# A change to a kernel

A Trainium2 kernel in Tile. Each change is traced through the code before it is run; then its result is given, and at the end why.

## The inputs

From the reference program:

~~~python
D_MODEL = 1024
BATCH = 1
SEQ = 512
DEPTH = 2
N_MIXERS = 2
N_A = (DEPTH + 1) // 2
N_B = DEPTH // 2
SSM_EXPAND = 2
D_INNER = SSM_EXPAND * D_MODEL
SSM_HEAD_DIM = 64
SSM_HEADS = D_INNER // SSM_HEAD_DIM
SSM_GROUPS = 8
SSM_HPG = SSM_HEADS // SSM_GROUPS
SSM_STATE = 128
CONV_K = 4
CONV_DIM = D_INNER + 2 * SSM_GROUPS * SSM_STATE
SSM_IN_DIM = D_INNER + CONV_DIM + SSM_HEADS
NORM_GROUP = D_INNER // SSM_GROUPS
CHUNK = 128
DT_MIN = 0.001
DT_MAX = 0.1
MLA_HEADS = 16
Q_LORA = 384
KV_LORA = 256
QK_NOPE = 64
QK_ROPE = 32
V_DIM = 64
QK_DIM = QK_NOPE + QK_ROPE
MLA_IN_DIM = Q_LORA + KV_LORA + QK_ROPE
ROPE_THETA = 10000.0
Q_BLOCK = 128
D_FF = 2816
EPS = 1e-6
DEPTH_2 = 1
HEAD_DIM = 64
BLOCK = 128
SWA_Q_HEADS = 8
SWA_KV_HEADS = 2
SWA_GROUP = SWA_Q_HEADS // SWA_KV_HEADS
WINDOW = 128
SWA_WIDTH = SWA_Q_HEADS * HEAD_DIM
KV_WIDTH = SWA_KV_HEADS * HEAD_DIM
LRU_WIDTH = D_MODEL // 4
LRU_BLOCKS = 8
LRU_BLOCK_W = LRU_WIDTH // LRU_BLOCKS
CONV_WIDTH = 4
LRU_C = 8.0
def setup_inputs(seed=0):
    out = dict(first_inputs(seed))
    for name, value in second_inputs(seed + 1).items():
        if name != "x":
            out[name + "_2"] = value
    return out
def setup_inputs(seed=0):
    import zlib
    import numpy as np
    out = dict(_drawn_inputs(seed))
    spreads = {}
    factors = {'mla_q_a_norm': 5.921,
     'mla_kv_a_norm': 3.462,
     'mla_q_norm': 5.507,
     'mla_k_norm': 5.454,
     'lru_ba_2': 64.0,
     'lru_bx_2': 50.66,
     'b_router_group_2': 18.292,
     'b_router_expert_2': 53.933,
     'norm_ffn_2': 2.84,
     'sinks_2': 3.836,
     'conv_b_2': 5.262}
    for name, (base, spread) in spreads.items():
        noise = np.random.default_rng([zlib.crc32(name.encode()), seed]).standard_normal(out[name].shape)
        drawn = base * np.exp(spread * noise) if base else spread * noise
        out[name] = jnp.asarray(drawn.astype(out[name].dtype))
    for name, factor in factors.items():
        out[name] = (out[name] * factor).astype(out[name].dtype)
    return out
~~~

## The kernel

This version passes the check below. Parts that the changes do not touch are left out, as marked.

~~~python
import numpy as np
from contextlib import ExitStack
import concourse.bass as bass
import concourse.tile as tile
from concourse import bacc, bass_utils, mybir
F32 = mybir.dt.float32
PE = mybir.EngineType.PE
F32R = mybir.dt.float32r
BF16 = mybir.dt.bfloat16
I32 = mybir.dt.int32
U32 = mybir.dt.uint32
AF = mybir.ActivationFunctionType
ALU = mybir.AluOpType
AX = mybir.AxisListType
PSUM = bass.MemoryType.PSUM
P = 128
S = 512
NT = S // P
D = 1024
DB = D // P
# ... lines 21 to 27 left out
def blk(i, n=P):
    return slice(i * n, (i + 1) * n)
# ... lines 30 to 34 left out
def col_unit(w):
    k = w.shape[0] // P
    return w.reshape(k, P, w.shape[1]).transpose(1, 0, 2).reshape(P, -1)
def row_units(w):
    return [col_unit(w[k:k + 2 * P, blk(dq, 512)]) for dq in range(2) for k in range(0, w.shape[0], 2 * P)]
def ffn_units(wg, wu, wd, parts=FF_HALVES):
    units = []
# ... lines 42 to 47 left out
def ssm_units(w_in, w_out):
    zdt = np.concatenate([w_in[:, :256], w_in[:, 6144:6176]], axis=1)
    units = [col_unit(zdt[blk(k, 512)]) for k in range(2)]
# ... lines 51 to 58 left out
class Stream:
# ... lines 60 to 88 left out
    def next(self, width, eng=None, pieces=1):
        raw = self.load(width)
        wh = self.pool.tile([P, max(width, 1024)], F32R, tag="wh", name="wh")
        wl = self.pool.tile([P, max(width, 1024)], F32R, tag="wl", name="wl")
        for i in range(pieces):
            c = blk(i, width // pieces)
            self.K.split(wh[:, c], wl[:, c], raw[:, c], eng)
        return wh, wl
class Kern:
# ... lines 98 to 102 left out
        self.ps = ep(name="ps", bufs=4, space=PSUM)
# ... lines 104 to 111 left out
    def pool(self, ctx, name, bufs=1, side=None):
        return ctx.enter_context(self.tc.tile_pool(name=name, bufs=bufs, reuse_waits="tile", side=side))
# ... lines 114 to 123 left out
        return self.ps.tile([P, S], F32, tag="ps", name=name)
# ... lines 125 to 145 left out
        for _ in range(3):
# ... lines 147 to 150 left out
    def rstd_cols(self, ssq, n, ps=None):
        nc, pool = self.nc, self.nrm
        ps = (ps or self.psum)("ps_ssq")
# ... lines 154 to 163 left out
        ps = (ps or self.psum)("ps_rb")
# ... lines 165 to 191 left out
    def ffn(self, x, wcols, st, bg=None):
        nc = self.nc
        with ExitStack() as ctx:
# ... lines 195 to 205 left out
            def hidden(pg, pu):
# ... lines 207 to 211 left out
                hh = act.tile([P, S], F32R, tag="ah", name="hh")
# ... lines 213 to 215 left out
            for f0, f1 in FF_HALVES:
                hs = []
# ... lines 218 to 231 left out
    def row_matmul(self, hs, st, evac, last=2):
        for _ in self.row_steps(len(hs), hs, st, evac, last):
            pass
    def row_steps(self, n, hs, st, evac, last=2):
# ... lines 236 to 256 left out
    def ssm(self, x, wcols, st, V, R):
        nc, C = self.nc, self.consts
        with ExitStack() as ctx:
            ctx.enter_context(self.tc.manual_schedule(engines={PE}))
            gtp = self.pool(ctx, "sgt", 16)
            gts, hs = [], []
            out = self.row_steps(16, hs, st, lambda d, p: nc.vector.tensor_add(x[d], x[d], p))
            def part(pool, b, hi, lo):
                hh = pool.tile([P, S], F32R, tag=hi, name="ghi")
# ... lines 266 to 284 left out
    def ssm_groups(self, ctx, gtp, gts, x, wcols, st, V, R):
        nc, C = self.nc, self.consts
        t1 = self.pool(ctx, "st1", 1)
        t2 = self.pool(ctx, "st2", 2)
# ... lines 289 to 298 left out
        def product(ps):
# ... lines 300 to 342 left out
        for _ in scan:
            yield
    def ssm_tables(self, t1, E, pz):
        nc, R, r = self.nc, E["R"], E["r"]
# ... lines 347 to 361 left out
    def ssm_decay(self, t1, E):
        nc, C, dta = self.nc, self.consts, E["dta"]
        W = NT * SH
        pa, pz, pt, pr = self.psum("pa"), self.psum("pz"), self.psum("pt"), self.psum("pr")
# ... lines 366 to 372 left out
        def perm(a):
# ... lines 374 to 381 left out
    def ssm_scan(self, g, t1, t2, gtp, gts, E):
        nc, C, V, R = self.nc, self.consts, E["V"], E["R"]
# ... lines 384 to 387 left out
        G = []
        for h in range(4):
# ... lines 390 to 392 left out
            nc.tensor.matmul(pR.rearrange("p (a b) -> p a b", b=P), C["identb"],
                             C["late"].unsqueeze(1).to_broadcast([P, NT, P]), start=False, stop=True)
            G.append(t1.tile([P, NT, P], F32, tag=f"G{h}", name=f"G{h}"))
# ... lines 396 to 487 left out
        T = lambda s: pool.tile([P, n], F32, tag=f"{tag}_{s}", name=f"{tag}_{s}")
        e, z, q, o = T("e"), T("z"), T("q"), T("o")
        nc.scalar.activation(e, v, AF.Abs)
        nc.scalar.activation(e, e, AF.Exp, scale=-1.0)
# ... lines 492 to 501 left out
MH, QD, HG = 16, 96, 4
def mla_units(w_in, w_q, w_kv, w_out):
    kv, cq = w_in[:, 384:], w_in[:, :384]
    units = [col_unit(cq[blk(k, 256)]) for k in range(4)]
# ... lines 506 to 511 left out
    nc, C = self.nc, self.consts
    with ExitStack() as ctx:
        per = self.pool(ctx, "mper", 1)
# ... lines 515 to 522 left out
        t2 = self.pool(ctx, "mt2", 2)
# ... lines 524 to 530 left out
    T = lambda n: pool.tile([P, NT, 16], F32, name=n)
# ... lines 532 to 549 left out
    T = lambda k: pool.tile([P, NT, n, 16], F32, tag=f"{tag}{k}", name=f"{tag}{k}")
# ... lines 551 to 569 left out
def mla_proj(self, t0, t1, t2, x, wcols, st, V, R, cs, qr, kn, v, ks):
    nc, C = self.nc, self.consts
# ... lines 572 to 576 left out
    parts = ((0, 384, (2, 2, 2, 2), ((0, 384),)), (384, 288, (3, 3, 2), ((384, 640), (640, 672))))
    rs = []
    cT = [None] * 5
    def latents(b0, b1):
        for b in range(b0, b1):
# ... lines 582 to 584 left out
            hh = self.xw.tile([P, S], F32R, tag=f"xh{b}", name=f"cth{b}")
# ... lines 586 to 615 left out
    def queries():
        for n in range(4):
# ... lines 618 to 637 left out
            nc.gpsimd.tensor_mul(qr[:, :, hd, :64], qr[:, :, hd, :64],
                                 hr[:, 0].unsqueeze(3).to_broadcast([P, NT, HG, 64]))
            yield
            self.rope(t1, qr[:, :, hd, 64:], qr[:, :, hd, 64:], qg, hr[:, 1], HG, "qro")
            yield
    queries = queries()
    for _ in range(4):
        next(queries)
    with self.tc.issue_after(last.ins if hasattr(last, "ins") else last):
        for _ in range(4):
            next(queries)
    for _ in range(4):
        next(queries)
    latents(3, 5)
    krp = t1.tile([P, NT, 32], F32, name="krp")
    self.rope(t1, krp.unsqueeze(2), prj[:, :, 640:].unsqueeze(2), kg, rs[1][:, 1].unsqueeze(2), 1, "kro")
# ... lines 654 to 656 left out
    for k in ks:
        nc.scalar.copy(k[64:], pk[:32])
    hs = t1.tile([P, 4, NT, HG], F32, name="hs")
    for n in range(4):
        pp = [self.pacc("ps_kv") for _ in range(NT)]
        w = st.next(1024)
# ... lines 663 to 667 left out
        for c in range(NT):
            pv = pp[c].rearrange("p (h d) -> p h d", d=P)
            nc.vector.tensor_copy(kn[:, c, hd], pv[:, :, :64])
            nc.scalar.copy(v[:, c, hd], pv[:, :, 64:])
        sk = t2.tile([P, NT, HG, 64], F32, tag="hsq", name="hsk")
        nc.scalar.square(sk, kn[:, :, hd])
        nc.vector.reduce_sum(hs[:, n], sk, axis=AX.X)
        nc.vector.tensor_scalar(hs[:, n], hs[:, n], 1.0 / 64, EPS, op0=ALU.mult, op1=ALU.add)
        kr = self.rsqrt(t2, hs[:, n].rearrange("p a b -> p (a b)"), NT * HG, "hk").rearrange("p (a b) -> p a b", a=NT)
        nc.gpsimd.tensor_mul(kn[:, :, hd], kn[:, :, hd], kr.unsqueeze(3).to_broadcast([P, NT, HG, 64]))
    return queries
def mla_attend(self, t2, t3, V, qr, kn, v, ks, gain, q, x, st):
    nc, C = self.nc, self.consts
    B, hs = {}, []
    def heads(h):
# ... lines 683 to 692 left out
        mx = t2.tile([P, NT], F32, tag="mx", name="mx")
        sm = t2.tile([P, NT], F32, tag="sm", name="sm")
        B[h] = dict(qT=qT, kT=kT, mx=mx, sm=sm)
    def scores(h, i):
        t, n = B[h], (i + 1) * P
        ps = self.pacc("ps_s")
        nc.tensor.matmul(ps[:, :n], t["qT"][:, blk(i)], t["kT"][:, :n], start=True, stop=False)
        nc.tensor.matmul(ps[:, blk(i)], C["identb"], C["causal"], start=False, stop=True)
        nc.vector.reduce_max(t["mx"][:, i:i + 1], ps[:, :n], axis=AX.X, negate=True)
        half = "a" if i < 2 else "b"
        pr = t3.tile([P, 256 if i < 2 else S], F32, tag="pr" + half, name="pr" + half)
        nc.scalar.activation(pr[:, :n], ps[:, :n], AF.Exp, bias=t["mx"][:, i:i + 1], accum_out=t["sm"][:, i:i + 1])
        t["pr", i] = pr
    def turn(h, i):
        t, n = B[h], (i + 1) * P
        pt = self.psum("ps_pT")
        for j in range(i + 1):
            nc.tensor.transpose(pt[:, blk(j)], t["pr", i][:, blk(j)], C["ident"])
        half = "a" if i < 2 else "b"
        pT = t3.tile([P, 256 if i < 2 else S], F32, tag="pT" + half, name="pT" + half)
        if i % 2:
            nc.scalar.copy(pT[:, :n], pt[:, :n])
        else:
            nc.vector.tensor_copy(pT[:, :n], pt[:, :n])
        t["pT", i] = pT
    def values(h, i):
        t = B[h]
        if i == 0:
            t["po"] = self.psum("ps_o")
        for j in range(i + 1):
            nc.tensor.matmul(t["po"][:, blk(i, 64)], t["pT", i][:, blk(j)], v[:, j, h], start=j == 0, stop=j == i)
# ... lines 724 to 726 left out
        nc.vector.reciprocal(ri, t["sm"])
# ... lines 728 to 730 left out
        nc.vector.tensor_mul(ob[:, :, h % 2], t["po"][:, :NT * 64].rearrange("p (a b) -> p a b", b=64),
                             ri.unsqueeze(2).to_broadcast([P, NT, 64]))
        del B[h]
    def turn_out(b):
# ... lines 735 to 737 left out
        hh = self.xw.tile([P, S], F32R, tag=f"xh{(b + 5) % 8}", name=f"oh{b}")
        hl = self.xw.tile([P, S], F32R, tag=f"xl{(b + 5) % 8}", name=f"ol{b}")
        self.split(hh, hl, p)
        hs.append((hh, hl))
    out = self.row_steps(8, hs, st, lambda d, p: nc.vector.tensor_add(x[d], x[d], p))
    N = MH * NT
    heads(0)
    for j in range(N + 6):
        h, i = divmod(j, NT)
        if j < N:
            scores(h, i)
        if i == 1 and h + 1 < MH:
            heads(h + 1)
        if 2 <= j < N + 2:
            turn(*divmod(j - 2, NT))
        if 3 <= j < N + 3:
            values(*divmod(j - 3, NT))
        if j % 8 == 5 and j > 8:
            turn_out(j // 8 - 1)
        next(q, None)
        if j >= N - 1 and j < N + 5:
            next(out)
    for _ in out:
        pass
for f in (mla, rope_tables, rope, rope_gains, mla_proj, mla_attend):
    setattr(Kern, f.__name__, f)
QPERM = (0, 4, 1, 5, 2, 6, 3, 7)
NE = 16
def hybrid_units(w_in, w_out):
    qa = np.concatenate([w_in[:, blk(h, 64)] for h in QPERM], axis=1)
    cols = lambda o: w_in[:, o:o + P]
# ... lines 769 to 775 stand in the diff
    for e in range(NE + 1):
        if e < NE:
            w = np.concatenate([wg[e], wu[e]], axis=1)
            units += [col_unit(w[blk(k, 256)]) for k in range(4)]
        if e > 0:
            units += [wd[e - 1, blk(k)] for k in range(2)]
    return units
def modulation(self, V):
    nc, C = self.nc, self.consts
# ... lines 785 to 793 left out
    yield
    for j in range(6):
        acc = pool.tile([P, D], F32, tag="macc", name="macc", bufs=1)
        for k in range(DB):
            w = pool.tile([P, D], F32, tag="mraw", name="mraw", bufs=2)
# ... lines 799 to 803 left out
            yield
# ... lines 805 to 810 left out
        if j > 1:
            row = pool.tile([1, D], F32, tag="mrow", name="mrow", bufs=1)
# ... lines 813 to 817 left out
            if j == 4:
                gain = pool.tile([1, D], F32, tag="macc", name="mgain", bufs=1)
# ... lines 820 to 822 left out
        yield
def modulated(self, x, gain, shift, scale, T):
    nc, pool, C = self.nc, self.nrm, self.consts
    ssq = pool.tile([P, S], F32, tag="ssq", name="ssq")
    for d in range(DB):
        if d == 0:
            nc.scalar.square(ssq, x[d])
        else:
            sq = pool.tile([P, S], F32, tag="sq", name="sq", bufs=2)
            nc.scalar.square(sq, x[d])
            nc.vector.tensor_add(ssq, ssq, sq)
    g = T.hx.tile([P, DB], F32, tag="gmod", name="gmod")
    nc.vector.scalar_tensor_tensor(g, scale, 1.0, gain, op0=ALU.add, op1=ALU.mult)
    def turn(q, copy):
        for c in range(NT):
# ... lines 838 to 840 left out
            copy(T.x[:, c, blk(q, 512)], p)
    turn(0, nc.scalar.copy)
    r = self.rstd_cols(ssq, D, self.pacc)
    turn(1, nc.scalar.copy)
    dg = pool.tile([P, NT, P], F32, tag="sq", name="dg", bufs=2)
# ... lines 846 to 850 left out
    for d in range(DB):
        h = pool.tile([P, S], F32, tag="sq", name="hm", bufs=2)
        nc.vector.tensor_mul(h, x[d], rb)
        nc.scalar.activation(h, h, AF.Identity, scale=g[:, d:d + 1], bias=shift[:, d:d + 1])
# ... lines 855 to 857 left out
        out.append((hi, lo))
    return out
def hybrid(self, ctx_out, x, st, V, R, T):
    nc, C, m = self.nc, self.consts, self.mod
    with ExitStack() as ctx:
        ctx.enter_context(self.tc.manual_schedule(engines={PE}))
        self.route_start(T, V, R)
        T.hx = self.pool(ctx, "hx")
        T.x = T.hx.tile([P, NT, D], F32, name="xtok")
        first = [st.next(1024) for _ in range(3)]
        h = self.modulated(x, V["norm_mix"], m[:, 0:8], m[:, 8:16], T)
        with ExitStack() as c1:
            hs, w, rest = self.hybrid_mix(ctx, c1, first, h, st, V, R, T)
        self.hybrid_out(ctx, hs, w, rest, T)
def hybrid_mix(self, ctx, c1, first, h, st, V, R, T):
    nc, C = self.nc, self.consts
# ... lines 874 to 877 left out
    nc.scalar.dma_start(gate, self.modrow[0:1].to_broadcast([P, D]))
    qk = {}
    def product(ps):
        w = st.next(1024)
        p = ps("ps_in")
        for k in range(DB):
            self.mm3(p, (w[0][:, blk(k)], w[1][:, blk(k)]), h[k], k == 0, k == DB - 1)
            if k == 3:
                yield
        return p
    def whole(gen):
        while True:
            try:
                next(gen)
# ... lines 892 to 899 left out
    pp = [self.pacc("ps_q") for _ in first]
# ... lines 901 to 903 left out
    pp.append(whole(product(self.pacc)))
    qa = []
    for b, p in enumerate(pp):
        t = swp.tile([P, S], F32, name=f"qa{b}")
        nc.scalar.mul(t, p, 0.125)
        qa.append(t)
    ka = swp.tile([P, S], F32, name="ka")
    nc.scalar.copy(ka, whole(product(self.psum)))
    vt = fxp.tile([P, NT, 388], F32, name="vt")
    pv = [self.pacc("ps_v") for _ in range(NT)]
    for u in range(4):
        w = st.next(776)
        for k in range(2):
            for c in range(NT):
                self.mm3(pv[c][:, :388], (h[2 * u + k][0][:, blk(c)], h[2 * u + k][1][:, blk(c)]),
                         (w[0][:, blk(k, 388)], w[1][:, blk(k, 388)]), u + k == 0, u == 3 and k == 1)
    for c in range(NT):
        nc.scalar.copy(vt[:, c], pv[c][:, :388])
    ya = swp.tile([P, NT, 512], F32, name="ya")
    yc = T.hx.tile([P, NT, 256], F32, name="yc")
    hs = [None] * DB
    F = {}
    def parts(b):
        hs[b] = tuple(self.xw.tile([P, S], F32R, tag=f"x{n}{b}", name=f"y{n}{b}") for n in "hl")
# ... lines 928 to 941 stand in the diff
            nc.tensor.transpose(p[:, blk(c)], ya[:, c, blk(b)], C["ident"])
        self.split(*parts(b), p)
    ra = T.hx.tile([P, NT], F32, name="ass")
    rc = T.hx.tile([P, NT], F32, name="css")
    def done_a(i):
        nc.scalar.activation(att.tile([P, S], F32, tag="pr", name="asq"), ya[:, i], AF.Square, accum_out=ra[:, i:i + 1])
# ... lines 948 to 952 left out
    def done_c(i):
        s = rc[:, i:i + 1]
        nc.scalar.activation(att.tile([P, S], F32, tag="pr", name="csq")[:, :256], yc[:, i], AF.Square, accum_out=s)
# ... lines 956 to 958 left out
    def turn_c(i):
        p = self.psum("ps_yT")
        for b in range(2):
            nc.tensor.transpose(p[:, blk(b)], yc[:, i, blk(b)], C["ident"])
        for b in range(2):
            self.split(hs[6 + b][0][:, blk(i)], hs[6 + b][1][:, blk(i)], p[:, blk(b)])
    w = []
    def out_weights():
        swc.close()
        how = self.pool(ctx, "how", 3, side="right")
        for k in range(DB):
            raw = st.load(1024)
            if k < 6:
                pool = how if k > 2 else self.wp
                hi = pool.tile([P, 1024], F32R, tag="wh", name="oh")
                lo = pool.tile([P, 1024], F32R, tag="wl", name="ol")
                hl = [(hi[:, blk(q, 512)], lo[:, blk(q, 512)]) for q in range(2)]
            else:
                hl = [[self.xp.tile([P, 512], F32R, tag=f"x{4 * k - 24 + 2 * q + i}", name="ox") for i in range(2)]
                      for q in range(2)]
            nc.gpsimd.tensor_mul(raw, raw, gate)
            for q in range(2):
                self.scaled_split(*hl[q], raw[:, blk(q, 512)], V["out_gain"][:, k:k + 1])
            w.append(hl)
    units = self.swa_units(att, sml, qa, ka, vt, ab, R, ya, done_a)
    na = len(units)
# ... lines 985 to 995 stand in the diff
        if 2 <= j < n + 2:
# ... lines 997 to 1009 stand in the diff
    B = {}
    def unit(i, tt, j):
        n = P if i == 0 else 2 * P
        k0, nb = (i + 1) * P - n, n // P
        q0 = 4 * j + 2 * tt
        hh = slice(q0, q0 + 2)
        U = {}
        def scores():
            if q0 == 0:
                B[i] = {k: sml.tile([P, 8], F32, tag="a" + k, name="a" + k) for k in ("mx", "sm", "es")}
            b = B[i]
            ps = self.pacc("ps_s")
            rr = blk(j, 64)
            pv = ps[:, :2 * n].rearrange("p (a b) -> p a b", a=2)
            nc.tensor.matmul(pv, C["identb"], ab[:, hh, 256 - n:], start=True, stop=False)
            for t in range(2):
                nc.tensor.matmul(pv[:, t], qa[2 * tt + t][rr, blk(i)], ka[rr, k0:k0 + n], start=False, stop=t == 1)
            nc.vector.reduce_max(b["mx"][:, hh], pv, axis=AX.X)
            nc.vector.tensor_max(b["mx"][:, hh], b["mx"][:, hh], R["sinks"][:, hh])
            nc.vector.tensor_scalar(b["mx"][:, hh], b["mx"][:, hh], -1.0, None, op0=ALU.mult)
            U["pr"] = att.tile([P, S], F32, tag="pr", name="pr")
            for t in range(2):
                nc.scalar.activation(U["pr"][:, t * n:t * n + n], pv[:, t], AF.Exp, bias=b["mx"][:, q0 + t:q0 + t + 1],
                                     accum_out=b["sm"][:, q0 + t:q0 + t + 1])
        def turn():
            pt = self.psum("ps_pT")
            for a in range(2 * nb):
                nc.tensor.transpose(pt[:, blk(a)], U["pr"][:, blk(a)], C["ident"])
            U["pT"] = att.tile([P, S], F32, tag="pT", name="pT")
            (nc.scalar.copy if j else nc.vector.tensor_copy)(U["pT"][:, :2 * n], pt[:, :2 * n])
        def values():
            b = B[i]
            if q0 == 0:
                b["po"] = self.psum("ps_o")
            for t in range(2):
                for a in range(nb):
                    nc.tensor.matmul(b["po"][:, blk(q0 + t, 64)], U["pT"][:, blk(t * nb + a)],
                                     vt[:, i + 1 - nb + a, blk(j, 64)], start=a == 0, stop=a == nb - 1)
            if q0 < 6:
                return
            nc.vector.tensor_add(b["es"], b["mx"], R["sinks"])
            nc.scalar.activation(b["es"], b["es"], AF.Exp)
            nc.vector.tensor_add(b["sm"], b["sm"], b["es"])
            nc.vector.reciprocal(b["sm"], b["sm"])
            nc.vector.tensor_mul(y[:, i].rearrange("p (a b) -> p a b", b=64),
# ... lines 1055 to 1061 stand in the diff
    v = pool.tile([P, NT, 4], F32, name="foxv")
    nc.vector.tensor_add(v, vt[:, :, 384:], R["fox_bf"].unsqueeze(1).to_broadcast([P, NT, 4]))
    nc.vector.tensor_scalar(v, v, -1.0, None, op0=ALU.mult)
    sp = self.softplus(pool, v.rearrange("p a b -> p (a b)"), 4 * NT, "fx").rearrange("p (a b) -> p a b", b=4)
    F["R"] = rhs = pool.tile([P, S], F32R, name="foxr")
    base = pool.tile([P, S], F32, name="foxb")
# ... lines 1068 to 1072 left out
    F["L"] = [pool.tile([P, S], F32R, name=f"foxl{h}") for h in range(4)]
    def finish():
        pr = self.psum("ps_cumT")
        for c in range(NT):
            for k in range(c + 1):
                nc.tensor.matmul(pr[:4, blk(c)], sp[:, k], C["tri"] if k == c else C["ones"], start=k == 0, stop=k == c)
        nc.scalar.copy(rhs[:4], pr[:4])
        nc.vector.tensor_sub(rhs[32:36], pr[:4], rhs[:4].bitcast(F32))
        for a, b in ((64, 0), (96, 32)):
            nc.vector.tensor_scalar(base[a:a + 4], rhs[b:b + 4].bitcast(F32), -1.0, None, op0=ALU.mult)
        for h in range(4):
            nc.gpsimd.tensor_scalar(F["L"][h], base, C["sel"][:, h:h + 1].bitcast(F32), None, op0=ALU.mult)
    return finish
# ... lines 1086 to 1130 stand in the diff
    nc.scalar.dma_start(bd, self.aps["lru_w"])
    small = lambda n, w=2: pool.tile([P, w], F32, tag=n, name=n)
    hb, nl, s4 = small("lru_hb", 4), small("lru_nl"), small("lru_s4")
    nc.vector.tensor_scalar(hb, V["lru_b"], 0.5, None, op0=ALU.mult)
    nc.vector.tensor_scalar(nl, V["lru_lam"], -1.0, None, op0=ALU.mult)
    sp = self.softplus(pool, nl, 2, "lsp")
# ... lines 1137 to 1139 left out
    for b in range(2):
        xc = T(0)
        p = yield from product(self.pacc)
        w = lambda k: V["lru_conv_w"][:, 2 * k + b:2 * k + b + 1]
        nc.scalar.activation(xc, p, AF.Identity, scale=w(3), bias=V["lru_conv_b"][:, b:b + 1])
        for k in (2, 1, 0):
            s = 3 - k
            nc.vector.scalar_tensor_tensor(xc[:, s:], p[:, :S - s], w(k), xc[:, s:], op0=ALU.mult, op1=ALU.add)
        yield
# ... lines 1149 to 1159 stand in the diff
            pg = self.pacc("ps_gate")
            nc.tensor.matmul(pg, bd[:, 2 * q + b], xc, start=True, stop=True)
            t = T(1 + q)
            nc.scalar.activation(t, pg, AF.Tanh, scale=0.5, bias=hb[:, 2 * q + b:2 * q + b + 1])
            g.append(t)
        nc.vector.tensor_scalar(g[0], g[0], 1.0, s4[:, b:b + 1], op0=ALU.add, op1=ALU.mult)
        a = T(3)
        nc.scalar.activation(a, g[0], AF.Exp, scale=-1.0)
# ... lines 1168 to 1173 left out
        nc.vector.scalar_tensor_tensor(u, u, 0.5, g[1], op0=ALU.mult, op1=ALU.mult)
        if b == 0:
            nc.scalar.square(ssq, u)
        else:
            q = self.nrm.tile([P, S], F32, tag="sq", name="lsq", bufs=2)
            nc.scalar.square(q, u)
# ... lines 1180 to 1186 stand in the diff
    yield
    rb = self.to_rows(self.xp, r, "x0")
    for b in range(2):
        nc.vector.tensor_mul(out[b], out[b], rb)
        self.split(*parts(4 + b), out[b])
    yield
def hybrid_out(self, ctx, hs, w, rest, T):
    nc, C = self.nc, self.consts
# ... lines 1195 to 1197 left out
    t2 = self.pool(ctx, "ho2", 2)
    shift, gain = rows.tile([P, D], F32, name="shift_f"), rows.tile([P, D], F32, name="gain_f")
    nc.scalar.dma_start(shift, self.modrow[1:2].to_broadcast([P, D]))
    nc.scalar.dma_start(gain, self.modrow[2:3].to_broadcast([P, D]))
    ss, hx, xT, r = {}, {}, {}, {}
    def out(c, q):
        p = self.pacc("ps_out")
        for k in range(DB):
            self.mm3(p, (hs[k][0][:, blk(c)], hs[k][1][:, blk(c)]), w[k][q], k == 0, k == DB - 1)
            if k == 3:
                yield
        cols = blk(q, 512)
        xq = T.x[:, c, cols]
        nc.vector.tensor_add(xq, xq, p)
        if q == 0:
            ss[c] = t2.tile([P, 2], F32, tag="oss", name="oss")
            hx[c] = t2.tile([P, D], F32, tag="oh", name="oh")
        nc.scalar.activation(t1.tile([P, 512], F32, tag="osq", name="osq"), xq, AF.Square, accum_out=ss[c][:, q:q + 1])
        nc.gpsimd.tensor_mul(hx[c][:, cols], xq, gain[:, cols])
# ... lines 1217 to 1222 left out
    def turn(c, q):
# ... lines 1224 to 1227 left out
        T.turned = nc.scalar.copy(t, p).ins
    def route(c):
        h = hx.pop(c)
# ... lines 1231 to 1235 left out
        L = t2.tile([P, 20], F32, tag="oL", name="oL")
        nc.vector.scalar_tensor_tensor(L, p[:, :20], r[c], T.rc, op0=ALU.mult, op1=ALU.add)
        return self.route_chunk(t2, c, L, T)
    def go(gen):
        for _ in gen:
            pass
    for c in reversed(range(NT)):
        first = c == NT - 1
        o = out(c, 0)
        next(o)
        if not first:
            turn(c + 1, 1)
# ... lines 1248 to 1253 left out
        next(o)
        turn(c, 0)
        go(o)
    turn(0, 1)
    weights = route(0)
    self.route_ranks(T)
    T.found = self.route_token(T.pool, T, 0)
# ... lines 1261 to 1271 left out
def token_rstd(self, pool, x):
# ... lines 1273 to 1275 left out
    nc.scalar.activation(sq, x, AF.Square, accum_out=ss)
    nc.vector.tensor_scalar(ss, ss, 1.0 / D, EPS, op0=ALU.mult, op1=ALU.add)
    return self.rsqrt(pool, ss, 1, "tr")
def route_start(self, T, V, R):
    nc, C = self.nc, self.consts
    tile_ = T.pool.tile
    T.h = self.dram.tile([S, D], F32, name="expert_in")
    T.mask = tile_([P, NT, NE], BF16, name="emask")
    T.weight = tile_([P, NT, NE], F32, name="eweight")
    C["onesb"] = tile_([P, P], BF16, name="onesb")
    nc.gpsimd.memset(C["onesb"], 1.0)
    T.gate_f = tile_([P, D], F32, name="gate_f")
    nc.scalar.dma_start(T.gate_f, self.modrow[3:4].to_broadcast([P, D]))
    wr = tile_([P, DB, 20], F32, name="wr")
    nc.scalar.dma_start(wr, self.aps["w_router"])
    ps = self.psum("ps_rc")
    for k in range(DB):
        nc.tensor.matmul(ps[:, :20], self.mod[:, 16 + k:17 + k].to_broadcast([P, P]), wr[:, k],
                         start=k == 0, stop=k == DB - 1)
    T.rc = tile_([P, 20], F32, name="rc")
    nc.vector.tensor_add(T.rc, ps[:, :20], R["b_router"])
    gc = tile_([P, DB], F32, name="gain_c")
    nc.vector.scalar_tensor_tensor(gc, self.mod[:, 24:32], 1.0, V["norm_ffn"], op0=ALU.add, op1=ALU.mult)
    T.wg = tile_([P, DB, 20], F32, name="wg")
    nc.vector.tensor_mul(T.wg, wr, gc.unsqueeze(2).to_broadcast([P, DB, 20]))
    T.place = tile_([P, NT, NE, 2], BF16, name="eplace")
# ... lines 1302 to 1308 stand in the diff
def route_chunk(self, pool, c, L, T):
    nc, C = self.nc, self.consts
    t = lambda n, w=1: pool.tile([P, w], F32, tag="r" + n, name="r" + n)
    def top(src, tag, n):
        mx, oh, k = t(tag + "m"), t(tag + "o", n), t(tag + "k")
        nc.vector.reduce_max(mx, src, axis=AX.X)
        nc.vector.scalar_tensor_tensor(oh, src, mx, C["order"][:, 16 - n:], op0=ALU.is_ge, op1=ALU.mult)
        nc.vector.reduce_max(k, oh, axis=AX.X)
        nc.vector.tensor_scalar(oh, oh, k, None, op0=ALU.is_equal)
        return mx, oh
    gm, go = top(L[:, :4], "g", 4)
# ... lines 1320 to 1323 left out
    nc.vector.tensor_tensor(v(E), v(L[:, 4:]), off.unsqueeze(2).to_broadcast([P, 4, 4]), op=ALU.add)
# ... lines 1325 to 1328 left out
    def weights():
        nm, e, gp = t("nm"), t("ge", 4), t("gp")
        nc.vector.tensor_scalar(nm, gm, -1.0, None, op0=ALU.mult)
        nc.scalar.activation(e, L[:, :4], AF.Exp, bias=nm, accum_out=gp)
        p2, w1 = t("p2"), t("w1")
        nc.vector.tensor_sub(p2, m2, m1)
        nc.scalar.activation(p2, p2, AF.Exp)
# ... lines 1336 to 1343 left out
def route_ranks(self, T):
    nc, C = self.nc, self.consts
    tile_ = T.pool.tile
    ps = self.psum("ps_rank")
    for c in reversed(range(NT)):
        for k in reversed(range(c + 1)):
            nc.tensor.matmul(ps[:, blk(c, NE)], C["before"] if k == c else C["onesb"], T.mask[:, k],
                             start=k == c, stop=k == 0)
    for c in reversed(range(NT)):
        nc.tensor.matmul(ps[:, blk(NT, NE)], C["onesb"], T.mask[:, c], start=c == NT - 1, stop=c == 0)
    rank = tile_([P, NT, NE], F32, name="erank")
    pv = ps[:, :NT * NE].rearrange("p (a b) -> p a b", b=NE)
    nc.vector.scalar_tensor_tensor(rank, pv, 1.0, T.mask, op0=ALU.add, op1=ALU.mult)
    T.rank = rank
    T.count = ps
def route_most(self, T):
    nc = self.nc
    most = T.pool.tile([P, 1], F32, name="most")
    nc.vector.reduce_max(most, T.count[:, blk(NT, NE)], axis=AX.X)
    T.most = T.pool.tile([P, 1], I32, name="most_i")
    nc.vector.tensor_copy(T.most, most)
def route_table(self, T):
    nc = self.nc
    rest = T.pool.tile([P, NT, NE], F32, name="erest")
    nc.vector.tensor_copy(T.parts[:, :, :, 0], T.weight)
    nc.vector.tensor_sub(rest, T.weight, T.parts[:, :, :, 0])
    nc.vector.tensor_copy(T.parts[:, :, :, 1], rest)
    nc.vector.tensor_sub(rest, rest, T.parts[:, :, :, 1])
# ... lines 1372 to 1383 stand in the diff
    nc.vector.tensor_add(tok, tok, ps[:, 0:1])
# ... lines 1385 to 1394 stand in the diff
    res = self.pool(ctx, "eres", side="right")
    a = res.tile([P, NT, D], F32, name="x_out")
    nf = res.tile([P, D], F32, name="norm_final")
    nc.scalar.dma_start(nf, self.aps["gain_rows"][:, blk(1, D)].to_broadcast([P, D]))
    with ExitStack() as c0:
        wp = self.pool(c0, "ewp", 10)
        t2 = self.pool(c0, "et2", 2)
# ... lines 1402 to 1405 left out
        def fetch(e):
            rows[e] = t3.tile([P, D], F32, tag="hg", name="hg")
            off = bass.IndirectOffsetOnAxis(ap=T.src[:, e:e + 1], axis=0)
            return nc.gpsimd.indirect_dma_start(out=rows[e], out_offset=None, in_=T.h[:, :], in_offset=off).ins
        def turn(e):
            h = tuple(t2.tile([P, DB, P], F32R, tag=n, name=n) for n in ("eh", "el"))
            self.transpose_split(rows.pop(e), *h)
            return h
        def find(e):
            self.route_token(t2, T, e)
            fetch(e)
            self.route_weight(T, e)
        fetched = fetch(0)
# ... lines 1419 to 1430 stand in the diff
            if 0 < e < NE:
                pg = self.pacc("ps_gu")
                self.expert_in(st, h, pg, 0)
            if e > 0:
                sT = tuple(t2.tile([P, 2, P], F32R, tag=n, name=n) for n in ("eah", "eal"))
# ... lines 1436 to 1441 left out
            if e + 1 < NE:
                h = turn(e + 1)
            if e + 3 < NE:
                find(e + 3)
            if e > 0:
                y = self.expert_down(t3, st, sT, T)
            if e >= NE - 1:
                last.append(y)
            elif e > 0:
                nc.gpsimd.indirect_dma_start(out=self.expert_out[:, :], in_=y, in_offset=None, compute_op=ALU.add,
                                             out_offset=bass.IndirectOffsetOnAxis(ap=T.dst[:, e - 1:e], axis=0))
# ... lines 1453 to 1460 left out
def expert_add(self, t2, t3, ys, T, a):
    nc, C = self.nc, self.consts
    pT = t3.tile([P, D], F32R, tag="hg", name="permT").rearrange("p (a b c) -> p a b c", a=2, b=NT)
    for i, tok in enumerate(T.tok[-2:]):
        nc.vector.tensor_scalar(tok, tok, 1.0, None, op0=ALU.add)
        for c in range(NT):
            nc.vector.tensor_scalar(pT[:, i, c], C["iota"], float(P * c), tok, op0=ALU.add, op1=ALU.is_equal)
    hl = [[t2.tile([P, DB, P], F32R, tag=n, name=n).rearrange("p a b -> p (a b)") for n in ("eh", "el")] for _ in ys]
# ... lines 1469 to 1471 left out
    for c, q in ((0, 0), (1, 0), (0, 1), (1, 1), (2, 0), (2, 1), (3, 0), (3, 1)):
        p = self.psum("ps_y")
        for i in range(4):
            nc.tensor.matmul(p, pT[:, i // 2, c], hl[i // 2][i % 2][:, blk(q, 512)], start=i == 0, stop=i == 3)
        aq = a[:, c, blk(q, 512)]
        nc.vector.tensor_add(aq, aq, p)
def final(self, pool, a, nf, out):
    nc = self.nc
    o = []
    for i in range(0, NT, 2):
        ss = pool.tile([P, 2], F32, tag="fs", name="fs")
        for c in range(2):
            o.append(pool.tile([P, D], F32, tag=("ey", "hg")[c], name="fo"))
            nc.scalar.activation(o[-1], a[:, i + c], AF.Square, accum_out=ss[:, c:c + 1])
# ... lines 1486 to 1495 left out
def expert_in(self, st, h, pg, u0):
    for u in range(u0, u0 + 2):
        w = st.next(1024, self.nc.gpsimd if u % 2 else None)
# ... lines 1499 to 1501 left out
def expert_down(self, t3, st, a, T):
    nc = self.nc
    pd = [self.pacc("ps_d") for _ in range(2)]
    ws = [st.next(1024) for _ in range(2)]
# ... lines 1506 to 1511 left out
def expert_rest(self, widths, T, a):
    nc, C = self.nc, self.consts
    with ExitStack() as ctx:
        t1 = self.pool(ctx, "xt1", 1)
        t2 = self.pool(ctx, "xt2", 2)
        wp = self.pool(ctx, "xwp", 3)
        rest = t1.tile([P, NT, NE], F32, name="rest")
        nc.vector.scalar_tensor_tensor(rest, T.rank, float(P), T.weight, op0=ALU.is_gt, op1=ALU.mult)
        pt = self.psum("ps_rT")
        for c in range(NT):
            nc.tensor.transpose(pt[:NE, blk(c)], rest[:, c], C["ident"])
# ... lines 1523 to 1525 left out
        nc.scalar.copy(cT, cz)
        nc.scalar.copy(cT[:NE], pt[:NE])
        nc.vector.tensor_sub(cT[32:32 + NE], pt[:NE], cT[:NE].bitcast(F32))
        hh = t1.tile([P, NT, DB, P], F32R, name="xhh")
        hl = t1.tile([P, NT, DB, P], F32R, name="xhl")
        for c in range(NT):
            h = t2.tile([P, D], F32, tag="xh", name="xh")
            nc.sync.dma_start(h, T.h[blk(c)])
            self.transpose_split(h, hh[:, c], hl[:, c])
# ... lines 1535 to 1537 left out
        def inner(e):
            pr = self.psum("ps_R")
            nc.tensor.matmul(pr, C["sel"][:64, e:e + 1].to_broadcast([64, P]), cT, start=True, stop=True)
            cr = t2.tile([P, S], F32, tag="xcr", name="xcr")
            nc.scalar.copy(cr, pr)
            pg = [self.pacc("ps_xg") for _ in range(4)]
            for u in range(4):
                w = st.next(1024)
                for q in range(2):
                    k = 2 * u + q
                    for f in range(4):
                        s = slice(q * 512 + f * P, q * 512 + (f + 1) * P)
                        self.mm3(pg[f].rearrange("p (a b) -> p a b", b=P), (w[0][:, s], w[1][:, s]),
                                 (hh[:, :, k], hl[:, :, k]), k == 0, k == DB - 1)
# ... lines 1552 to 1588 left out
def shape_consts():
    i = np.arange(P)
    f = np.float32
    sq = {
# ... lines 1593 to 1597 left out
        "iota": np.tile(i[None, :] + 1, (P, 1)).astype(f),
# ... lines 1599 to 1644 left out
    row = {
        "dt_bias": i["ssm_dt_bias"][0], "a_log": i["ssm_a_log"][0], "d_skip": i["ssm_d"][0],
        "q_norm": i["mla_q_norm"][0], "k_norm": i["mla_k_norm"][0], "sinks": i["sinks_2"][0],
        "fox_bf": i["fox_bf_2"][0],
        "b_router": np.concatenate([i["b_router_group_2"][0], i["b_router_expert_2"][0]]),
        "inv_freq": inv, "order": np.arange(16, 0, -1).astype(f),
# ... lines 1651 to 1676 left out
    t = K.cst.tile([P, nv], F32, name="cols")
    K.nc.sync.dma_start(t, K.aps["cols"])
    return named(t, COLS)
def load_consts(K, V):
    nc = K.nc
    C = K.consts
# ... lines 1683 to 1685 left out
        C[name] = sq[:, blk(n)]
# ... lines 1687 to 1697 left out
    R = named(rt, ROWS)
# ... lines 1699 to 1704 left out
def body(tc, aps, out, widths, stages=ALL):
    with ExitStack() as ctx:
        K = Kern(ctx, tc, aps)
        nc = K.nc
        T = Tokens()
        with ExitStack() as c0:
# ... lines 1711 to 1714 left out
            V = load_cols(K)
# ... lines 1716 to 1719 left out
            R = load_consts(K, V)
# ... lines 1721 to 1757 left out
~~~

## The check

Each version is built for the chip and then run in the instruction-level simulator with its race detector on. The run must end, and the outputs must be finite and agree with the reference within bounds. A version can fail by a data race, a semaphore race, a deadlock, NaN or inf, wrong values, a read of memory that it has not written, or a refusal by the build. The simulator fills memory that was never written with NaN and refuses most reads of bytes that still belong to an earlier tile. Tile gives a tile its slot at its first write; tiles of one tag take their slots in the order in which the code first writes them, while other ready work may be reordered; a deadlock over slots is found when the kernel is built. The race detector takes semaphore waits and drains, with what follows from them, as order. Queue order serves between TensorE's matmuls and transposes, except in the row-tile case below; on another engine it does not order a compute instruction's write after an earlier compute instruction's read, whatever the distance. It also counts as data races, when nothing orders them, two engines on one PSUM bank and 32-partition quadrant, reads included; two matmuls from different row tiles of one tiling mode into one bank and quadrant; and two Pool instructions in which different Q7 cores both read or both write the same 16 partitions, the cores being counted from each operand's start partition. A wait on an engine's compute instruction covers its earlier compute instructions. Most reads of SBUF or PSUM bytes last written under another tensor's name are refused, padding included.

## Change 1, to the kernel above

~~~diff
--- before.py
+++ after.py
@@ -769,7 +769,7 @@
     units = [col_unit(qa[:, blk(i)]) for i in range(4)] + [col_unit(cols(512))]
     tok = np.concatenate([w_in[:, 640:768], w_in[:, 1792:2052]], axis=1)
     units += [col_unit(tok[blk(i, 256)]) for i in range(4)]
-    units += [col_unit(cols(o)) for o in (1280, 1408, 1536, 1664, 768, 1024, 896, 1152)]
+    units += [col_unit(cols(o)) for o in (768, 1024, 896, 1152, 1280, 1536, 1408, 1664)]
     return units + [w_out[blk(k)] for k in range(DB)]
 def moe_units(wg, wu, wd):
     units = []
@@ -928,14 +928,15 @@
         return hs[b]
     def projections():
         gates = self.fox_prepare(fxp, vt, R, F)
-        for i in range(4):
+        yield from self.lru(product, V, parts, T.hx, lambda: keys(gates))
+    def keys(gates):
+        for n, i in enumerate((0, 2, 1, 3)):
             t = F[i] = fxp.tile([P, S], F32, name=f"qkc{i}")
             p = yield from product(self.pacc)
             nc.scalar.activation(t, p, AF.Copy, scale=0.125 if i < 2 else 1.0)
-            if i == 1:
+            if n == 0:
                 gates()
             yield
-        yield from self.lru(product, V, parts, T.hx)
     def turn_a(b):
         p = self.psum("ps_yT")
         for c in range(NT):
@@ -985,11 +986,17 @@
     units += self.fox_units(att, sml, F, vt, yc, done_c)
     n = len(units)
     fill = projections()
-    at = {na + 4: lambda: (parts(6), parts(7))}
+    ends = [j for j, u in enumerate(units) if j >= na and (j == len(units) - 1 or units[j + 1][3] != u[3])]
+    at = {}
+    def add(j, f):
+        at.setdefault(j, []).append(f)
+    add(na + 2, lambda: (parts(6), parts(7)))
     for b in range(4):
-        at[na + 6 + b] = lambda b=b: turn_a(b)
-    for i in range(NT - 1):
-        at[na + 10 + 4 * i] = lambda i=i: turn_c(NT - 1 - i)
+        add(na + 5 + b, lambda b=b: turn_a(b))
+    for i, j in enumerate(ends[:-1]):
+        add(max(j + 6, na + 9), lambda i=i: turn_c(NT - 1 - i))
+    add(na + 8, lambda: [0 for _ in fill])
+    add(na + 8, out_weights)
     for j in range(n + 3):
         if j < n:
             units[j][0]()
@@ -997,13 +1004,13 @@
             units[j - 2][1]()
         if 3 <= j:
             units[j - 3][2]()
-        next(fill, None)
-        if j in at:
-            at[j]()
-        if j == na + 11:
-            for _ in fill:
-                pass
-            out_weights()
+        for _ in range(1 + (j in (2, 5))):
+            next(fill, None)
+        for f in at.pop(j, ()):
+            f()
+    for j in sorted(at):
+        for f in at[j]:
+            f()
     return hs, w, lambda: turn_c(0)
 def swa_units(self, att, sml, qa, ka, vt, ab, R, y, done):
     nc, C = self.nc, self.consts
@@ -1055,7 +1062,7 @@
                                  b["po"].rearrange("p (a b) -> p a b", b=64),
                                  b["sm"].unsqueeze(2).to_broadcast([P, 8, 64]))
             done(i)
-        return scores, turn, values
+        return scores, turn, values, i
     return [unit(i, tt, j) for i in range(NT) for tt in range(2) for j in range(2)]
 def fox_prepare(self, pool, vt, R, F):
     nc, C = self.nc, self.consts
@@ -1086,45 +1093,50 @@
 def fox_units(self, att, sml, F, vt, y, done):
     nc, C = self.nc, self.consts
     B = {}
-    def unit(i, h):
-        n = (i + 1) * P
-        rr = slice(64 * (h % 2), 64 * (h % 2) + 64)
+    def unit(i, hs):
+        n, m = (i + 1) * P, len(hs)
+        h0, hh = hs[0], slice(hs[0], hs[-1] + 1, 2)
         U = {}
         def scores():
-            if h == 0:
+            if h0 == 0:
                 B[i] = {k: sml.tile([P, 4], F32, tag="c" + k, name="c" + k) for k in ("mx", "sm")}
             b = B[i]
             ps = self.pacc("ps_s")
-            nc.tensor.matmul(ps[:, :n], F[h // 2][rr, blk(i)], F[2 + h // 2][rr, :n], start=True, stop=False)
-            nc.tensor.matmul(ps[:, :n], F["L"][h][:, blk(i)], F["R"][:, :n], start=False, stop=False)
-            nc.tensor.matmul(ps[:, blk(i)], C["identb"], C["causal"], start=False, stop=True)
-            nc.vector.reduce_max(b["mx"][:, h:h + 1], ps[:, :n], axis=AX.X, negate=True)
+            pv = ps[:, :m * n].rearrange("p (a b) -> p a b", a=m)
+            for a, h in enumerate(hs):
+                rr = blk(h % 2, 64)
+                nc.tensor.matmul(pv[:, a], F["L"][h][:, blk(i)], F["R"][:, :n], start=True, stop=False)
+                nc.tensor.matmul(pv[:, a], F[h // 2][rr, blk(i)], F[2 + h // 2][rr, :n], start=False, stop=False)
+                nc.tensor.matmul(pv[:, a, blk(i)], C["identb"], C["causal"], start=False, stop=True)
+            nc.vector.reduce_max(b["mx"][:, hh], pv, axis=AX.X, negate=True)
             U["pr"] = att.tile([P, S], F32, tag="pr", name="pr")
-            nc.scalar.activation(U["pr"][:, :n], ps[:, :n], AF.Exp, bias=b["mx"][:, h:h + 1],
-                                 accum_out=b["sm"][:, h:h + 1])
+            for a, h in enumerate(hs):
+                nc.scalar.activation(U["pr"][:, a * n:a * n + n], pv[:, a], AF.Exp, bias=b["mx"][:, h:h + 1],
+                                     accum_out=b["sm"][:, h:h + 1])
         def turn():
             pt = self.psum("ps_pT")
-            for j in range(i + 1):
+            for j in range(m * (i + 1)):
                 nc.tensor.transpose(pt[:, blk(j)], U["pr"][:, blk(j)], C["ident"])
             U["pT"] = att.tile([P, S], F32, tag="pT", name="pT")
-            (nc.scalar.copy if h % 2 else nc.vector.tensor_copy)(U["pT"][:, :n], pt[:, :n])
+            (nc.scalar.copy if h0 % 2 else nc.vector.tensor_copy)(U["pT"][:, :m * n], pt[:, :m * n])
         def values():
             b = B[i]
-            if h == 0:
+            if h0 == 0:
                 b["po"] = self.psum("ps_o")
-            for j in range(i + 1):
-                nc.tensor.matmul(b["po"][:, blk(h, 64)], U["pT"][:, blk(j)], vt[:, j, P + 64 * h:P + 64 * h + 64],
-                                 start=j == 0, stop=j == i)
-            if h < 3:
+            for a, h in enumerate(hs):
+                for j in range(i + 1):
+                    nc.tensor.matmul(b["po"][:, blk(h, 64)], U["pT"][:, blk(a * (i + 1) + j)],
+                                     vt[:, j, P + 64 * h:P + 64 * h + 64], start=j == 0, stop=j == i)
+            if hs[-1] < 3:
                 return
             nc.vector.reciprocal(b["sm"], b["sm"])
             nc.vector.tensor_mul(y[:, i].rearrange("p (a b) -> p a b", b=64),
                                  b["po"][:, :256].rearrange("p (a b) -> p a b", b=64),
                                  b["sm"].unsqueeze(2).to_broadcast([P, 4, 64]))
             done(i)
-        return scores, turn, values
-    return [unit(i, h) for i in reversed(range(NT)) for h in range(4)]
-def lru(self, product, V, parts, pool):
+        return scores, turn, values, i
+    return [unit(i, hs) for i in reversed(range(NT)) for hs in (((0, 2), (1, 3)) if i < 2 else ((0,), (1,), (2,), (3,)))]
+def lru(self, product, V, parts, pool, between):
     nc, C = self.nc, self.consts
     T = lambda i: self.xp.tile([P, S], F32, tag=f"x{i}", name=f"l{i}")
     bd = T(7).rearrange("p (a b) -> p a b", a=4)
@@ -1149,11 +1161,12 @@
         p = yield from product(self.pacc)
         gb, u = T(6), T(4 + b)
         nc.scalar.copy(gb, p)
-        nc.scalar.square(u, gb)
-        nc.vector.tensor_scalar(u, u, 0.044715, 1.0, op0=ALU.mult, op1=ALU.add)
-        nc.vector.tensor_mul(u, u, gb)
+        nc.gpsimd.tensor_mul(u, gb, gb)
+        nc.gpsimd.tensor_scalar(u, u, 0.044715, 1.0, op0=ALU.mult, op1=ALU.add)
+        nc.gpsimd.tensor_mul(u, u, gb)
         nc.scalar.activation(u, u, AF.Tanh, scale=float(np.sqrt(2.0 / np.pi)))
-        nc.vector.scalar_tensor_tensor(u, u, 1.0, gb, op0=ALU.add, op1=ALU.mult)
+        nc.gpsimd.tensor_scalar(u, u, 1.0, None, op0=ALU.add)
+        nc.gpsimd.tensor_mul(u, u, gb)
         yield
         g = []
         for q in range(2):
@@ -1180,7 +1193,8 @@
             nc.vector.tensor_add(ssq, ssq, q)
         out.append(u)
         yield
-    for _ in range(4):
+    yield from between()
+    for _ in range(2):
         yield
     r = self.rstd_cols(ssq, 256)
     yield
@@ -1302,7 +1316,7 @@
     for i in range(2):
         nc.gpsimd.tensor_copy(T.place[:, :, :, i], C["place"][:, blk(i, NT)].unsqueeze(2).to_broadcast([P, NT, NE]))
     T.parts = tile_([P, NT, NE, 3], BF16, name="eparts")
-    T.tok = []
+    T.tok, T.perm = [], {}
     T.src = tile_([P, NE], U32, name="esrc")
     T.dst = tile_([P, NE], U32, name="edst")
     T.w = tile_([P, NE], F32, name="ew")
@@ -1372,12 +1386,12 @@
     nc.vector.tensor_copy(T.parts[:, :, :, 2], rest)
 def route_token(self, pool, T, e):
     nc, C = self.nc, self.consts
-    T.perm = pool.tile([P, NT, P], BF16, tag="perm", name="perm", bufs=3 if e else 1)
-    nc.vector.tensor_tensor(T.perm, C["iota"].unsqueeze(1).to_broadcast([P, NT, P]),
+    perm = T.perm[e] = pool.tile([P, NT, P], BF16, tag="perm", name="perm", bufs=3 if e else 1)
+    nc.vector.tensor_tensor(perm, C["iota"].unsqueeze(1).to_broadcast([P, NT, P]),
                             T.rank[:, :, e:e + 1].to_broadcast([P, NT, P]), op=ALU.is_equal)
     ps = self.psum("ps_place")
     for c in range(NT):
-        nc.tensor.matmul(ps[:, :2], T.perm[:, c], T.place[:, c, e], start=c == 0, stop=c == NT - 1)
+        nc.tensor.matmul(ps[:, :2], perm[:, c], T.place[:, c, e], start=c == 0, stop=c == NT - 1)
     tok = pool.tile([P, 1], F32, tag="ptok", name="ptok")
     T.tok.append(tok)
     nc.vector.tensor_scalar(tok, ps[:, 1:2], 128.0, 8192.0, op0=ALU.mult, op1=ALU.add)
@@ -1385,10 +1399,10 @@
     nc.vector.tensor_scalar(T.src[:, e:e + 1], tok, float(S - 1), None, op0=ALU.min)
     return nc.vector.tensor_scalar(T.dst[:, e:e + 1], tok, C["spare"], None, op0=ALU.min).ins
 def route_weight(self, T, e):
-    nc = self.nc
+    nc, perm = self.nc, T.perm.pop(e)
     ps = self.psum("ps_weight")
     for c in range(NT):
-        nc.tensor.matmul(ps[:, :3], T.perm[:, c], T.parts[:, c, e], start=c == 0, stop=c == NT - 1)
+        nc.tensor.matmul(ps[:, :3], perm[:, c], T.parts[:, c, e], start=c == 0, stop=c == NT - 1)
     nc.vector.reduce_sum(T.w[:, e:e + 1], ps[:, :3], axis=AX.X)
 def moe(self, ctx, widths, V, R, T, out):
     nc, C = self.nc, self.consts
@@ -1419,12 +1433,14 @@
         with ExitStack() as c1:
             for i in (T.found, T.turned, fetched):
                 c1.enter_context(self.tc.issue_after(i))
-            self.route_weight(T, 0)
-            find(1)
-            find(2)
+            for e in (1, 2):
+                self.route_token(t2, T, e)
+                fetch(e)
             h = turn(0)
             pg = self.pacc("ps_gu")
             self.expert_in(st, h, pg, 0)
+            for e in range(3):
+                self.route_weight(T, e)
         most = nc.values_load(T.most[0:1, 0:1], min_val=0, max_val=S)
         s, last = None, []
         for e in range(NE + 1):
~~~

### Trace

1. The hunks, in order.
- `hybrid_units`: column order becomes (768, 1024, 896, 1152, 1280, 1536, 1408, 1664).
- `projections`/`keys`: `lru` runs first; `F[0..3]` and `gates()` move inside it, order (0, 2, 1, 3).
- `at` table: lists per trip; `parts(6/7)`, `turn_a`, `turn_c`, `out_weights` move earlier.
- Main loop: two `next(fill)` at j = 2, 5; leftovers run after the loop.
- `swa_units`: returns `i`.
- `fox_units`: two heads per unit for i < 2 in one `ps_s` bank; matmul order changed; strided `mx`.
- `lru`: gelu arithmetic to GpSimd; `between()` before `rstd_cols`.
- `route_token`/`route_weight`: `T.perm` per expert.
- `moe`: three `route_weight` calls delayed; tags `perm`, `ptok`, `hg`, `ps`.

2. Weight order. `lru` takes per block b a conv product, then a gate product: 768, 1024, 896, 1152, as before. `keys` takes i = 0, 2, 1, 3 against 1280, 1536, 1408, 1664. The old mapping was F0=1280, F1=1408, F2=1536, F3=1664; the new one is the same. Scale `i < 2` still follows i.

3. When is each `F` entry made? na = 4·2·2 = 16. Trip j runs `units[j][0]()` before its `next(fill)`. The nexts done before trip j number j + 2 for j > 5.
- `product` yields once at k == 3. Per block b the printed yields are: product, after conv, product, after gelu, after `out.append`: 5. Two blocks give 10. Lines 1137-1139 and 1168-1173 are left out; the old count checks them. In the old code `keys` had 8 yields first, and the rest was drained at na + 11, so it gives no bound. The printed count of 10 is used.
- Next 11: `F[0]` tile made, product yields. Next 12: F0 written, `gates()` runs (`F["R"]`, `F["L"]`). Next 13-14: F2. Next 15-16: F1. Next 17-18: F3 written.
- Before trip 16: 18 nexts. Unit 16 (i = 3, h = 0) needs F0, F2, L, R: all written. Units for h = 2 come at trip 18 (20 nexts) and need F1, F3, so two further hidden yields would still be tolerated. The order (0, 2, 1, 3) gives that slack.
- `fox_prepare` runs at the first next; `vt` is written before the loop.

4. Remainder of `lru`. Nexts 19, 20 are the two idle yields (trips 16, 17). Next 21 (trip 18): `rstd_cols`. Next 23 (trip 20): `to_rows`, `parts(4)`, `parts(5)`. `parts(4+b)` takes tags `xh4/5`, `xl4/5`, held by `h[4]`, `h[5]`; their last reader is the F3 product at next 18, earlier in TensorE order. `parts(6/7)` at trip 18 only makes tiles, written at `turn_c`. `turn_a` at trips 21-24 reuses `xh0..3` after all products. No slot waits on a later TensorE reader.

5. Fox unit list: i=3 at 16-19, i=2 at 20-23, i=1 at 24-25, i=0 at 26-27; n = 28. `ends` = [19, 23, 25, 27]. `turn_c(3)` at max(25, 25) = 25, `turn_c(2)` at 29, `turn_c(1)` at 31, beyond the last trip 30, so it runs in the leftover loop. `values` of the last unit of each i runs at 22, 26, 28, 30; each `turn_c` follows its `yc[:, i]` write. `turn_c(0)` is returned and runs later. SWA's last `values` is at trip 18, before `turn_a(0)` at 21.

6. `out_weights` at trip 24, after `turn_a(3)` (added first to that list) and the drain. `swc.close()` therefore follows the last printed read of `ya`, `qa`, `ka`. Which pools `swc` holds is left out; the old code also closed it with fox units outstanding, but the printed closing fact is that fox units name `att`, `sml`, `F`, `vt`, `yc` and no `swp` tile, and that `swp` tiles have no reader after trip 24. The `ox` tiles take tags x0..x7 for k = 6, 7; `out[b]` (x4, x5) and `rb` (x0) have their readers issued at trip 20.

7. Paired scores, `has_written`. For i = 1: n = 256, m = 2, 512 columns, one bank. Head a = 0: start matmul on columns 0-255, two accumulations, stop. Head a = 1: start clears the bits of the bank, not data, by the Trainium skill (PSUM — Partial Sum Buffer); head 0's group is already complete and only read afterwards. Its causal matmul `pv[:, a, blk(1)]` lands on columns 384-511, inside what the start matmul set. For i = 0: 256 columns, same pattern.

8. Does the pairing put two row tiles in one bank? Pairs are (0, 2) and (1, 3): `rr = blk(h % 2, 64)` is equal for both heads, so both K = 64 matmuls use the same row tile. The L·R and causal matmuls are K = 128, another tiling mode. Consecutive units take separate `pacc` tiles. No conflict arises.

9. Strided statistics. `hh` = slice(0, 3, 2) gives columns 0, 2; slice(1, 4, 2) gives 1, 3; single heads slice(h, h+1, 2). `reduce_max` over [P, m, n] yields [P, m], matching. `h0 == 0` allocates `mx`, `sm`, `po` on the first unit; `hs[-1] < 3` returns for (0, 2), so normalisation waits for (1, 3), when all four `sm` columns exist. `pr` columns a·n + blk(j) equal block a(i+1)+j, the index used in `turn` and `values`: at most 4 blocks, 512 columns. In `po`, groups are sequential on disjoint 64-column ranges.

10. PSUM slots (`ps`, bufs 4). With two units per i, `po[1]` lives trips 27-28, `po[0]` 29-30. `pt` and `ps_yT` are evacuated in their own trip. `sm` for i = 0 is first written at trip 26 while i = 2 is released in trip 26's `values` and i = 1 lives: three live `sm` tiles. Is `bufs` enough? The pool line is left out. If it were 2, the Exp with `accum_out` at trip 26 would wait on the `values` of unit 23, whose matmuls need only `pT` of trip 25; ScalarE and VectorE work may be reordered, and `pr` of unit 23 already exists. TensorE's next dependence on unit 26 is its `turn` at trip 28. The wait resolves without a cycle.

11. GpSimd gelu. `gb`, `u` are SBUF tiles (`gb` copied from PSUM by ScalarE), full 128 partitions from partition 0, so each Q7 core keeps its own 16. (u+1)·gb equals the old fused form. Tile orders Pool→ACT→Pool through `u`.

12. Routing. `perm[0]` sits in `T.pool` with bufs 1; `perm[1]`, `perm[2]` take two of three `t2` slots. `find(3)` comes after all three `route_weight`. `ptok` in `t2` (bufs 2) holds e = 1, 2 as before. `hg` order is unchanged: fetch 0, 1, 2, then `turn(0)`. `T.w[:, e]` is written before the loop's `expert_down`. Each `ps_place` and `ps_weight` is read at once. `pop(e)` finds keys 0, 1, 2.

13. Weighing. No step reached a failure. The riskiest new access is unit 16's read of F2 and unit 18's of F3, closed by `range(1 + (j in (2, 5)))`, which gives 18 and 20 nexts against 14 and 18 needed; next is the shared scores bank, closed by `rr = blk(h % 2, 64)` with pairs (0, 2), (1, 3). Residual risk lies in slot deadlock or space from unseen pool sizes. The forecast is a pass.

Verdict before the run: it passes the check (chance of passing: 70 in 100).

### Result

The version passed the check.

## Why change 1 passed

A near version failed with a data race:

~~~text
PsumBankConflict: PSUM bank conflict (core 0): PE WRITE(ps_s_17917) and the earlier PE WRITE(ps_s_17917) both use PSUM bank 5, partitions 0-31, and nothing orders them: the earlier instruction is PE instruction #10843 and engine PE is only synchronized with PE instructions through #10823. PSUM collision: two Tensor Engine matmuls from different row tiles (stationary operands at SBUF partitions 0 and 64, tiling mode 64x128) write the same PSUM bank quadrant (partitions 0-127 and 0-127) without ordering. The PE array runs different row tiles of one tiling mode concurrently; on trn2 this is NRT error 1004 (PSUM_COLLISION) at 4 or more fp32 columns per matmul and silently wrong sums at 1-2 colum [cut]
~~~

From that version to this one:

~~~diff
--- before.py
+++ after.py
@@ -770,5 +770,5 @@
     tok = np.concatenate([w_in[:, 640:768], w_in[:, 1792:2052]], axis=1)
     units += [col_unit(tok[blk(i, 256)]) for i in range(4)]
-    units += [col_unit(cols(o)) for o in (1280, 1408, 1536, 1664, 768, 1024, 896, 1152)]
+    units += [col_unit(cols(o)) for o in (768, 1024, 896, 1152, 1280, 1536, 1408, 1664)]
     return units + [w_out[blk(k)] for k in range(DB)]
 def moe_units(wg, wu, wd):
@@ -1096,5 +1096,5 @@
     def unit(i, hs):
         n, m = (i + 1) * P, len(hs)
-        h0, hh = hs[0], slice(hs[0], hs[-1] + 1)
+        h0, hh = hs[0], slice(hs[0], hs[-1] + 1, 2)
         U = {}
         def scores():
@@ -1136,6 +1136,5 @@
             done(i)
         return scores, turn, values, i
-    heads = (((0, 1, 2, 3),), ((0, 1), (2, 3)), ((0,), (1,), (2,), (3,)), ((0,), (1,), (2,), (3,)))
-    return [unit(i, hs) for i in reversed(range(NT)) for hs in heads[i]]
+    return [unit(i, hs) for i in reversed(range(NT)) for hs in (((0, 2), (1, 3)) if i < 2 else ((0,), (1,), (2,), (3,)))]
 def lru(self, product, V, parts, pool, between):
     nc, C = self.nc, self.consts
~~~

The place most likely to break is the shared `ps_s` bank in `fox_units`. For i < 2 a unit packs two heads into one tile: 2·256 = 512 columns at i = 1 and 2·128 = 256 at i = 0. Each head's query-key matmul reads `F[h // 2][rr, blk(i)]` with `rr = blk(h % 2, 64)`, so even heads use the row tile at partition 0 and odd heads the one at 64.

The deciding rule is that two matmuls from different row tiles of one tiling mode must not write one bank and quadrant without ordering. The message states it, and so does the Trainium skill (PSUM — Partial Sum Buffer); queue order is not enough.

The near version grouped `(0, 1, 2, 3)` and `((0, 1), (2, 3))`, which mixes parities in one tile. Its message names `ps_s_17917`, stationary operands at partitions 0 and 64, mode 64x128. The pair is likely the query-key matmuls of heads 0 and 1 at i = 1, the first mixed unit issued.

The pairs `((0, 2), (1, 3))` keep one parity per tile, and `slice(hs[0], hs[-1] + 1, 2)` puts the maxima in the matching `mx` columns. The same `rr` slicing was safe before the change because each tile held one head. The remaining hunk of the diff, the column order in `hybrid_units`, changes which weights each `product` receives and not which matmuls write `ps_s`, so it has no part in this message. Neither version is shown run on a chip: not run.

The trace in hindsight. The forecast was right. Step 8 decided it: both heads of a pair share `rr`. Step 13 ranked that risk second, behind the `F` timing.

Two phrases of step 3 are false. Step 3 says of the left-out lines "the old count checks them"; that count gives no bound, as the step then states. Its numbers recount: 14 and 18 nexts needed, 18 and 20 issued. Step 3 also says that the order (0, 2, 1, 3) gives the slack of two yields. It does not: `F[3]` is written at next 18 in either order, and in the order (0, 1, 2, 3) `F[2]` would be written at next 16 against 18 issued. The slack comes from the two extra nexts at j = 2 and 5.

Step 3 (yields in `lru`), step 6 (pools in `swc`), step 8 (`pacc` slots) and step 10 (`bufs` of `sml`) rested on left-out lines. The result settles these for the build and the simulator: no slot deadlock, no lack of space, no early read of `F`.

To carry over. When a change packs several heads into one PSUM tile and their matmuls slice operands by partition, as with `blk(h % 2, 64)`, list each matmul's start partition and tiling mode. Within one mode, all unordered writers of a bank and quadrant must use the same row tile.
